# A change to a kernel

A Trainium2 kernel in raw Bass. Each change is traced through the code before it is run; then its result is given, and at the end why.

## The inputs

From the reference program:

~~~python
D_MODEL = 1024
BATCH = 1
SEQ = 256
DEPTH = 2
CTX_LEN = 256
GRID_W = 64
EPS = 1e-6
N_MOD = 9
D_FF = 2816
FNET_GROUPS = 4
FNET_GROUP_DIM = 128
FNET_DIM = FNET_GROUPS * FNET_GROUP_DIM
NA_HEADS = 8
NA_HEAD_DIM = 64
NA_DIM = NA_HEADS * NA_HEAD_DIM
NA_KH = 8
NA_KW = 16
AB_IN_DIM = FNET_DIM + 3 * NA_DIM
AB_OUT_DIM = FNET_DIM + NA_DIM
MLA_HEADS = 8
MLA_NOPE = 128
MLA_ROPE = 64
MLA_V = 128
MLA_Q_RANK = 384
MLA_KV_RANK = 128
MLA_IN_DIM = MLA_Q_RANK + MLA_KV_RANK + MLA_ROPE
ROPE_BASE = 10000.0
Q_BLOCK = 128
N_EVEN = (DEPTH + 1) // 2
N_ODD = DEPTH // 2
DEPTH_2 = 1
ATTN_GROUPS = ((128, 1), (512, 4), (2048, 16))
N_ATTN_GROUPS = 3
HEADS_PER_GROUP = 8
HEAD_DIM_A = 64
ATTN_GROUP_WIDTH = HEADS_PER_GROUP * HEAD_DIM_A
ATTN_QKV_WIDTH = N_ATTN_GROUPS * ATTN_GROUP_WIDTH
DN_HEADS = 8
DN_HEAD_DIM = 128
DN_WIDTH = DN_HEADS * DN_HEAD_DIM
CONV_WIDTH = 4
CHUNK = 64
N_EXPERT_GROUPS = 4
EXPERTS_PER_GROUP = 4
N_EXPERTS = N_EXPERT_GROUPS * EXPERTS_PER_GROUP
def setup_inputs(seed=0):
    out = dict(first_inputs(seed))
    for name, value in second_inputs(seed + 1).items():
        if name != "x":
            out[name + "_2"] = value
    return out
def setup_inputs(seed=0):
    import zlib
    import numpy as np
    out = dict(_drawn_inputs(seed))
    spreads = {}
    factors = {'norm_g': 3.672,
     'ab_rpb': 8.0,
     'mla_g_q': 8.0,
     'mla_g_kv': 8.0,
     'q_norm_2': 5.176,
     'k_norm_2': 8.0,
     'dn_out_norm_2': 2.88,
     'b_router_group_2': 5.364,
     'b_router_expert_2': 8.0,
     'norm_ple_2': 18.278}
    for name, (base, spread) in spreads.items():
        noise = np.random.default_rng([zlib.crc32(name.encode()), seed]).standard_normal(out[name].shape)
        drawn = base * np.exp(spread * noise) if base else spread * noise
        out[name] = __import__('jax').numpy.asarray(drawn.astype(out[name].dtype))
    for name, factor in factors.items():
        out[name] = (out[name] * factor).astype(out[name].dtype)
    return out
~~~

## The kernel

This version passes the check below. Parts that the changes do not touch are left out, as marked.

~~~python
from contextlib import ExitStack, contextmanager
import numpy as np
import concourse.bass as bass
from concourse import mybir
F32 = mybir.dt.float32
F32R = mybir.dt.float32r
ALU = mybir.AluOpType
ACT = mybir.ActivationFunctionType
AX = mybir.AxisListType
P = 128
D = 1024
KT = D // P
SEQ = 256
TOK = 2 * SEQ
QT = SEQ // P
# ... lines 16 to 19 left out
EPS = 1e-6
NEG = -1e30
UNIT = 8 * P
SLOTS = 4
LOOK = 3
GATES_FIRST = 8
FIRST_GROUP = 3
NA_SCALE = 64 ** -0.5
MLA_SCALE = 192 ** -0.5
# ... lines 29 to 47 left out
FIRST, COUNT, READS = {}, {}, {}
_u, _r = 0, (1, 1, 1, 1)
for _name, _n, _, _g in STREAM:
    FIRST[_name], COUNT[_name], READS[_name] = _u, _n, _r
# ... lines 52 to 63 left out
    if stage not in POSITION:
# ... lines 65 to 73 left out
    for name, n, _, _ in STREAM:
# ... lines 75 to 97 left out
PLAN = load_plan()
# ... lines 99 to 122 left out
        for (t, per), s in zip(tallies, starts):
            t.base, t.k = i * per + s, 0
        yield i
        for t, per in tallies:
            assert t.k == per, (t.k, per)
    for (t, per), s in zip(tallies, starts):
        t.base, t.k = s + n * per, 0
def host_constants():
# ... lines 131 to 142 left out
    inv = 10000.0 ** (-np.arange(0, 32, 2, dtype=np.float32) / 32)
# ... lines 144 to 152 left out
    rope = np.concatenate([rot2, np.tile(np.cos(ang).T, (2, 1)), np.tile(np.sin(ang).T, (2, 1))], 1)
    t, k = np.arange(SEQ)[:, None], np.arange(SEQ)[None, :]
    ok = [(k <= t) & ((t - k) % dil == 0) & (t - k <= win) for win, dil in ((128, 1), (512, 4), (2048, 16))]
    add = [np.where(o, 0.0, NEG) for o in ok]
    by_residue = n.reshape(P, 2).T.reshape(-1)
    add = [a[by_residue][:, by_residue] for a in add]
# ... lines 159 to 178 left out
def chunk_maker(inputs):
# ... lines 180 to 182 left out
    def units(w):
        return np.ascontiguousarray(fm(w)).reshape(w.shape[1] // P, P, -1)
# ... lines 185 to 193 left out
    def down(w):
        a = fm(w)
        n, _, kt, _ = a.shape
        per = -(-kt // 8)
# ... lines 198 to 202 left out
    def pack(w, per):
        a = fm(w)
        n, _, kt, _ = a.shape
# ... lines 206 to 214 left out
    ab, ml = f["ab_w_in"][0], f["mla_w_in"][0]
    rope_w = ml[:, 512:]
    uq = f["mla_w_uq"][0].reshape(384, 8, 192)
    uq = np.concatenate([uq[:, :, :128].reshape(384, 1024), uq[:, :, 128:].reshape(384, 512)], 1)
    eg = f["w_expert_gate_2"][0].reshape(16, D, 256).transpose(1, 0, 2).reshape(D, 4096)
# ... lines 220 to 226 stand in the diff
        "b_z": units(w_in[:, 7680:8704]), "b_gates": units(w_in[:, 8720:8720 + 10 * P]),
        "b_late": units(w_in[:, 8720 + 10 * P:]),
        "branch_a": pack(f["w_branch_a_2"][0], 2), "branch_b": units(f["w_branch_b_2"][0]),
# ... lines 230 to 239 left out
def host_inputs(inputs):
    f = {k: np.asarray(v) for k, v in inputs.items()}
    cols = lambda v: v.reshape(-1, P).T
    feat = lambda a: a.T.reshape(-1, P, a.shape[0]).transpose(1, 0, 2)
    rows = lambda v: np.broadcast_to(v.reshape(1, -1), (P, v.size))
    cond = np.stack([cols(f["c"][0]), cols(f["c_ctx"])], 2).reshape(P, -1)
# ... lines 246 to 257 left out
    bias = np.where(inside, f["ab_rpb"][0][:, ri, ci], np.float32(NEG))
    bias = bias.reshape(8, QT, P, SEQ).transpose(2, 0, 1, 3)
# ... lines 260 to 268 left out
def build_program(nc, dram, out, last_phase="ple"):
    ctx = ExitStack()
    phases = PHASES[:PHASES.index(last_phase) + 1]
    with ctx:
        def sb(name, shape, dt=F32):
# ... lines 274 to 281 left out
        raw = [raw_all[:, s * UNIT:(s + 1) * UNIT] for s in range(SLOTS)]
        whi = [sb(f"whi{s}", [P, UNIT], F32R) for s in range(SLOTS)]
        wlo = [sb(f"wlo{s}", [P, UNIT], F32R) for s in range(SLOTS)]
        H = KT * TOK
# ... lines 286 to 296 left out
        gbuf = [sb(f"gbuf{j}", [P, TOK]) for j in range(2)]
        std = [sb(f"std{j}", [P, TOK]) for j in range(2)]
        sqb = gbuf
# ... lines 300 to 304 left out
        cond = sb("cond", [P, KT, 32])
        same_row = sb("same_row", [P, 2])
        eps, zero = sb("eps", [P, 1]), sb("zero", [P, 1])
        small = sb("small", [P, 512])
        ident, ones = base[:, 0:P], base[:, P:2 * P]
# ... lines 310 to 314 left out
        def W(at, *shape):
            n = int(np.prod(shape))
            return view(work[:, at:at + n], shape)
        def R(at, *shape):
            n = int(np.prod(shape))
            return view(a_all[:, at:at + n], shape)
# ... lines 321 to 326 left out
        h_hi, h_lo = (view(h_all[:, j * H:(j + 1) * H], (KT, TOK)) for j in range(2))
# ... lines 328 to 343 left out
        def P_(name):
            a, b = PCOL[name]
            return par[:, a:b]
        lin = ctx.enter_context(nc.psum_tensor("lin", [P, 4, 512], F32))
        pair = [ctx.enter_context(nc.psum_tensor(f"pair{j}", [P, 2, 512], F32)) for j in range(2)]
        norm_bank = pair[1][:, 1]
# ... lines 350 to 356 left out
        units_done = sem("units_done")
        lin_read = [sem(f"lin_read{b}") for b in range(4)]
# ... lines 359 to 361 left out
        def S(name):
            if name not in made:
                made[name] = sem(name)
            return made[name]
        A_U, A_Q, A_K, A_V = (j * 2048 for j in range(4))
        A_DFT, A_BIAS, A_FV, A_P, A_PT, A_OSB = 8192, 9472, 13568, 14592, 16128, 17664
        M_CQ, M_CKV, M_KR, M_QR = 0, 768, 1280, 1792
        M_CQH, M_CQL, M_CKH, M_CKL = 2816, 3584, 4352, 4864
        M_KRR, M_QRR, M_QN, M_KN, M_V, M_P, M_PT, M_ROPE, M_OSB = (
# ... lines 371 to 397 left out
        def softmax_items(kind):
            items = []
            for qt in range(QT):
                q0 = qt * P
                for h in range(8):
                    half, t2 = slice(64 * (h % 2), 64 * (h % 2) + 64), h // 2
                    if kind == "window":
                        q, k, v = W(A_Q, 4, TOK), W(A_K, 4, TOK), W(A_V, 4, 512)
                        bias = W(A_BIAS, 8, QT * SEQ)[:, h, qt * SEQ:(qt + 1) * SEQ]
# ... lines 407 to 433 left out
        def softmax_groups(kind):
            out = []
            for g in range(4):
# ... lines 437 to 441 left out
                if kind == "mla":
                    out.append((128, h_hi[:, 4 * hb:4 * hb + 4, t], h_lo[:, 4 * hb:4 * hb + 4, t]))
                if kind == "banded":
# ... lines 445 to 458 stand in the diff
            return std[t % 4 // 2][:, SEQ * (t % 2):SEQ * (t % 2 + 1)]
        def out_square(n):
            return (std[0], std[1], gbuf[0], gbuf[1])[n][:, :]
# ... lines 462 to 482 left out
        NORMS = {
# ... lines 484 to 508 left out
        def width(stage, j):
            return 6 * P if stage.startswith("down") and j % 3 == 2 else SIZES[stage]
# ... lines 511 to 518 left out
        inv, inv_t, lower = W(D_T, 16, P), W(D_TT, 16, P), W(D_A, 16, P)
        attn_t = W(D_AT, 16, P)
        new_v, state, mixed = W(D_A, 16, P), W(D_T, 8, P), W(D_T + 1024, 8, P)
        LEVELS = 7
        ROUNDS = 4 * LEVELS
# ... lines 524 to 530 stand in the diff
            return (2 * r + c // 2, c % 2) if r < 4 else (4 * (r - 4) + c, 0)
        q1_bank, new_t_bank, new_bank = pair[0][:, 0], pair[0][:, 1], pair[1][:, 0]
# ... lines 533 to 878 left out
        def _(pool):
# ... lines 880 to 899 left out
        def _(act):
            own = Tally(act_own)
            item = [0]
            group = [0]
            squares = [0]
            def done_here(ins):
                act.wait_ge(act_own, own.inc(ins))
            def norm_root(ph):
                n, cols, src = NORMS[ph]
                for k in range(KT if src == "load" else KT - 1):
# ... lines 910 to 912 left out
                    else:
# ... lines 914 to 917 left out
                        act.wait_ge(lin_read[k % 4], READS[src][k % 4] + k // 4 + 1)
                    for dst, gain in squares_for(ph):
                        scale = 1.0 if gain is None else gain[:, k:k + 1]
# ... lines 921 to 930 left out
                act.activation(rstd, inv_mean, ACT.Sqrt).then_inc(S("rstd_ready"), 1)
            def norm_high(ph):
                n, cols, _ = NORMS[ph]
                for k in range(KT):
                    act.wait_ge(S("h_scaled"), 8 * n + k + 1)
                    for s in range(cols // SEQ):
                        t = slice(s * SEQ, (s + 1) * SEQ)
# ... lines 938 to 943 stand in the diff
                        if k + 2 < 8:
# ... lines 945 to 947 left out
            def first_high(j):
                act.wait_ge(raw_loaded[j], 16)
                act.activation(whi[j][:, :], raw[j], ACT.Copy).then_inc(S("first_high"), 1)
# ... lines 951 to 956 left out
            def copy_out(stage, cols, place, func=ACT.Copy, scale=1.0, wait=None):
                def one(i, j):
                    b = j % 4
                    act.wait_ge(units_done, i * 4 + FIRST[stage] + j + 1)
                    act.activation(place(i * 4 + j), lin[:, b, 0:cols], func, scale=scale).then_inc(lin_read[b], 1)
# ... lines 962 to 993 left out
            def wide_turn(stage, i, last):
                for p in range(2):
# ... lines 996 to 998 left out
                    act.activation(right_copy(p, 0), lin[:, g, SEQ:TOK], ACT.Copy).then_inc(S("right_copied"), 1)
                    wide_high(stage, i, g + 3, last)
                    act.wait_ge(lin_read[g], i + READS[stage][g] + 1)
                    act.activation(gbuf[p][:, 0:SEQ], gbuf[p][:, 0:SEQ], ACT.Silu).then_inc(S("wide_gate"), 1)
                    wide_high(stage, i, g + 4, last)
                    act.wait_ge(units_done, i * 4 + FIRST[stage] + g + 2)
                    act.activation(right_copy(p, 1), lin[:, g + 1, SEQ:TOK], ACT.Copy).then_inc(S("right_copied"), 1)
            def wide_high(stage, i, j, last):
# ... lines 1007 to 1010 left out
                slot, loads, _ = PLAN[stage, j]
                act.wait_ge(raw_loaded[slot], (i + loads) * 16)
                act.wait_ge(units_done, i * 4 + (u0 - SLOTS + 1))
                act.activation(whi[u0 % SLOTS][:, :], raw[slot][:, :], ACT.Copy).then_inc(S("wide_high"), 1)
            def copy_modulations(n):
                act.wait_ge(pairs_done, 8 * n)
# ... lines 1017 to 1050 stand in the diff
                N, n0, g0 = len(items), item[0], item[0] // 4
                lead = LEAD if beside else 0
# ... lines 1053 to 1094 left out
            def compact_root(kind):
                tiles_, inv = COMPACT[kind]
# ... lines 1097 to 1099 left out
            def cast_high(stage, n):
                u = FIRST[stage] + n
# ... lines 1102 to 1108 stand in the diff
                    act.activation(conv_out(n), conv_y(n), ACT.Tanh).then_inc(S("conv_tanh"), 1)
                if part == "early":
                    cast_high(*(("b_conv", n + LOOK) if n + LOOK < 24 else ("b_z", n + LOOK - 24)))
                if part == "middle":
                    act.wait_ge(units_done, FIRST["b_conv"] + n + 1)
                    if n >= 4:
                        act.wait_ge(S("conv_final"), n - 3)
                    act.activation(conv_y(n), conv_bank(n), ACT.Copy, scale=conv_taps[:, n, 3:4]).then_inc(S("conv_first"), 1)
# ... lines 1117 to 1120 left out
                if part == "late" and 0 <= n - 2 < 16:
# ... lines 1122 to 1125 left out
                    act.activation(compact_square(t), conv_out(t), ACT.Square).then_inc(S("delta_sq"), 1)
                if part == "late" and n == 18:
                    compact_root("delta")
            def high_part(groups, g, g0):
                kind, (dv, hi, _) = groups[g]
# ... lines 1131 to 1137 stand in the diff
            first_high(1)
            copy_block(1)
            for ph in phases:
# ... lines 1141 to 1146 left out
                if ph == "mixer_a":
                    for n in range(12):
                        act.wait_ge(units_done, FIRST["ab_uqk"] + n + 1)
                        act.activation(W(A_U, 12, TOK)[:, n], lin[:, n % 4], ACT.Copy,
                                       scale=NA_SCALE if n // 4 == 1 else 1.0).then_inc(lin_read[n % 4], 1)
                    for b in range(4):
                        act.wait_ge(units_done, FIRST["ab_v"] + 4)
                        act.activation(W(A_V, 4, 512)[:, b], lin[:, b], ACT.Copy).then_inc(lin_read[b], 1)
                    for n in range(8):
                        act.wait_ge(S("dft_inner"), n + 1)
                        if n >= 2:
                            act.wait_ge(S("dft_outer"), n - 1)
# ... lines 1159 to 1176 stand in the diff
                    for n in range(8):
                        act.wait_ge(units_done, FIRST["mla_uv"] + n // 4 + 1)
                        act.activation(W(M_V, 4, 1024)[:, n % 4, (n // 4) * 512:(n // 4 + 1) * 512], lin[:, n % 4],
                                       ACT.Copy).then_inc(lin_read[n % 4], 1)
                    softmaxes("mla")
                if ph == "attn_b":
                    for t in range(24):
                        src = by_residue(lin[:, t % 4, 0:SEQ])
                        act.wait_ge(units_done, FIRST["b_qk"] + t + 1)
                        if t >= 4:
                            act.wait_ge(S("qk_summed"), t // 4)
                        act.activation(view(compact_square(t), (2, P)), src, ACT.Square).then_inc(S("qk_sq"), 1)
                        act.activation(W(B_QK, 24, 2, P)[:, t], src, ACT.Copy).then_inc(lin_read[t % 4], 1)
                    compact_root("qk")
                    act.wait_ge(S("ba_full"), 1)
                    act.activation(ba_copy, ba_wide, ACT.Copy).then_inc(S("ba_copied"), 1)
# ... lines 1193 to 1222 left out
        def _(dve):
            own = Tally(vec)
            item, group = [0], [0]
            def link(ins):
                dve.wait_ge(vec, own.inc(ins))
            def split(stage, i, j):
                bs = body(stage)
                j, i = j % bs, i + j // bs
                u0 = FIRST[stage] + j
                u, s, n = i * bs + u0, u0 % SLOTS, width(stage, j)
                if isinstance(i, int):
                    slot, loads, _ = PLAN[stage, i * bs + j]
                else:
                    slot, loads, _ = PLAN[stage, j]
                    assert all(PLAN[stage, k][:2] == (slot, loads + k // SLOTS - j // SLOTS) for k in range(j, COUNT[stage], bs))
                    loads = i * (bs // SLOTS) + loads
                r = raw[slot]
                dve.wait_ge(raw_loaded[slot], loads * 16)
                if not isinstance(u, int) or u >= SLOTS:
                    dve.wait_ge(units_done, u - SLOTS + 1)
                if stage in WIDE_FROM and (not isinstance(i, int) or high_count(stage, i, j) > 0):
                    dve.wait_ge(S("wide_high"), high_count(stage, i, j) + WIDE_CASTS[stage])
                elif isinstance(i, int) and (stage, i * bs + j) in HIGH_MADE:
                    dve.wait_ge(S("high_made"), HIGH_MADE[stage, i * bs + j])
                else:
                    link(dve.tensor_copy(whi[s][:, 0:n], r[:, 0:n]))
                dve.tensor_tensor(wlo[s][:, 0:n], r[:, 0:n], whi[s][:, 0:n].bitcast(F32), ALU.subtract)\
                    .then_inc(weights_split, 1)
# ... lines 1251 to 1258 left out
            def through(stage, turn=None):
                bs, n = body(stage), COUNT[stage]
                whole, rest = divmod(n, bs)
                def one(i, j, last):
                    if stage == "up0" and i == j == 0:
                        pass
                    elif last:
                        split_ahead(stage, i * bs + j)
                    else:
                        split(stage, i, j + LOOK)
                    if turn:
                        turn(i, j)
                    if isinstance(i, int) and group_after(stage, i * bs + j - 2) is not None:
                        take_modulations(group_after(stage, i * bs + j - 2))
                loops = whole - 1 if rest == 0 else whole - (1 if rest < LOOK else 0)
                if loops >= 2 and stage not in POSITION:
                    with counted(dve, 0, loops, (own, per_turn(stage, turn))) as i:
                        for j in range(bs):
                            one(i, j, False)
                else:
                    loops = 0
                for i in range(loops, whole + (rest > 0)):
                    for j in range(bs if i < whole else rest):
                        one(i, j, True)
# ... lines 1283 to 1285 left out
            def parts(hi, lo, src, sem_):
                link(dve.tensor_copy(hi, src))
                dve.tensor_tensor(lo, src, hi.bitcast(F32), ALU.subtract).then_inc(sem_, 1)
# ... lines 1289 to 1422 left out
            def add_to_x(stage, j_unit, d, scale_of, cols):
# ... lines 1424 to 1444 left out
                if d == KT - 1:
                    dve.wait_ge(lin_read[b], READS[stage][b] + d // 4 + 1)
                    last_square(stage, cols)
            def down(stage, cols, layer=None, m=None):
                per = COUNT[stage] // KT
# ... lines 1450 to 1455 left out
            def out_stage(stage, cols, layer=None, m=None, ahead=0):
                for j in range(KT):
                    if j >= ahead:
# ... lines 1459 to 1476 stand in the diff
                lead = LEAD if beside else 0
                def maximum(t):
                    kind, (_, cols, mask, _) = items[t]
                    dve.wait_ge(S("scores_full"), n0 + t + 1)
                    if mask is None:
                        dve.tensor_reduce(neg_max(n0 + t), score_bank(kind, t)[:, 0:cols], AX.X, ALU.max, negate=True)\
                            .then_inc(S("max_ready"), 1)
                    else:
                        if t >= 3:
                            dve.wait_ge(S("exp_ready"), n0 + t - 2)
                        dve.tensor_tensor_reduce(W(B_SC, 3, 512)[:, t % 3, 0:cols], score_bank(kind, t)[:, 0:cols], mask,
                                                 -NA_SCALE, -NEG, ALU.add, ALU.min, neg_max(n0 + t))\
# ... lines 1489 to 1494 stand in the diff
                    for half in range(2):
                        if 0 <= 2 * u + half < N:
                            maximum(2 * u + half)
                        if half and u >= 4 and u % 2 == 0:
                            scale_group(groups, (u - 4) // 2, n0, g0)
                        if aside:
                            aside(2 * (u + lead) + half, "middle")
                            aside(2 * (u + lead) + half, "late")
                    if u >= 5 and u % 2:
                        low_part(groups, (u - 5) // 2, g0)
                low_part(groups, N // 4 - 1, g0)
                item[0] += N
            def invert_sums(g, n0, g0):
                dve.wait_ge(S("exp_ready"), n0 + 4 * g + 4)
                dve.reciprocal(inverse_sums(g0 + g), group_sums(g0 + g)).then_inc(S("sums_inverted"), 1)
# ... lines 1510 to 1523 left out
            def compact_scale(kind, n):
                at, gain = compact_pair(kind, n)
# ... lines 1526 to 1553 left out
            def conv_final(n):
                dve.wait_ge(S("conv_tanh"), n + 1)
                dve.scalar_tensor_tensor(conv_out(n), conv_out(n), 1.0, conv_y(n), ALU.add, ALU.mult).then_inc(S("conv_final"), 1)
            def low_part(groups, g, g0):
                kind, (dv, hi, lo) = groups[g]
                dve.wait_ge(S("o_hi"), g0 + g + 1)
                dve.tensor_tensor(lo, out_tiles(kind, dv, g), hi.bitcast(F32), ALU.subtract).then_inc(S("ot_done"), 1)
# ... lines 1561 to 1564 left out
            link(dve.memset(eps[:, :], EPS))
# ... lines 1566 to 1575 stand in the diff
                dve.wait_ge(S("ada_turned"), n)
                src = pair[0][:, 1].rearrange("p (c g r) -> p g c r", c=4, g=4)[:, :, :, 0:2]
                dst = mods[:, 16 * n:16 * n + 16, :]
                dve.tensor_copy(dst.rearrange("p (g c) s -> p g c s", g=4), src).then_inc(S("mods_copied"), 1)
# ... lines 1580 to 1616 left out
            for ph in phases:
# ... lines 1618 to 1623 left out
                if ph == "mixer_a":
# ... lines 1625 to 1627 left out
                    for b in range(4):
                        dve.wait_ge(lin_read[b], READS["ab_v end"][b])
                    for n in range(8):
# ... lines 1631 to 1633 left out
                        parts(h_hi[:, g, t], h_lo[:, g, t], pair[1][:, n % 2, 0:SEQ], S("dft_outer_read"))
                    softmaxes("window", "context")
# ... lines 1636 to 1664 stand in the diff
                    dve.wait_ge(S("w_small_in"), 16)
                    for at, w_at, n in ((0, 0, 16), (256, 128, 20)):
# ... lines 1667 to 1734 left out
        def _(pe):
# ... lines 1736 to 1739 left out
            def bank_free(stage, b, nth):
                pe.wait_ge(lin_read[b], nth + READS[stage][b])
            def stationary(out_, slot, cols, hi, lo, start, stop, norm_of=None):
                for n, c in enumerate(cols):
                    if norm_of:
                        pe.wait_ge(S("h_ready"), 8 * NORMS[norm_of][0] + n + 1)
                    a, b = whi[slot][:, c * P:(c + 1) * P], wlo[slot][:, c * P:(c + 1) * P]
                    pe.matmul(out_, a, hi[n], start=start and n == 0, stop=False)
                    pe.matmul(out_, a, lo[n], start=False, stop=False)
                    ins = pe.matmul(out_, b, hi[n], start=False, stop=stop and n == len(cols) - 1)
                return ins
# ... lines 1751 to 1767 left out
            def norm(ph):
                n, cols, src = NORMS[ph]
                nt = cols // P
                squares = squares_for(ph)
# ... lines 1772 to 1801 left out
            def keep_busy(stage, times):
                slot = ready(stage, 0, 0)
                bank_free(stage, 0, 0)
                for _ in range(times):
                    pe.matmul(lin[:, 0], whi[slot][:, 0:P], whi[slot][:, 0:512], start=True, stop=True)
# ... lines 1807 to 1812 stand in the diff
                    for j, slot in enumerate(slots):
# ... lines 1814 to 1824 stand in the diff
                        beside(k)
            def panels(stage, cols, norm_of=None, beside=None, between=None, behind=None):
# ... lines 1827 to 1858 left out
            def tiles(v, cols):
                return [v[:, k, 0:cols] for k in range(KT)]
# ... lines 1861 to 1905 left out
            def ffn(up, down_, cols, beside=None, between=None, behind=None):
# ... lines 1907 to 1909 left out
                per = COUNT[down_] // KT
# ... lines 1911 to 1931 left out
                else:
# ... lines 1933 to 1952 stand in the diff
                N, n0, g0 = len(items), item[0], item[0] // 4
                lead = LEAD if beside else 0
# ... lines 1955 to 2114 left out
            def small_turn(out_, copied, select, n):
                for tt in range(QT):
                    ins = pe.matmul(out_[:, tt * n:(tt + 1) * n], copied[:, tt * P:(tt + 1) * P], select, start=tt == 0, stop=tt == QT - 1)
# ... lines 2118 to 2125 stand in the diff
            turn_block(1)
            sum_block(2)
            for ph in phases:
# ... lines 2129 to 2133 left out
                if ph == "mixer_a":
# ... lines 2135 to 2172 left out
                    pe.wait_ge(S("bias_in"), 16)
                    pe.wait_ge(S("dft_outer_read"), 8)
# ... lines 2175 to 2188 stand in the diff
                        for half in range(2):
                            n = 2 * j + half
# ... lines 2191 to 2197 stand in the diff
                        bank_free("mla_uk", n % 4, n // 4)
# ... lines 2199 to 2204 stand in the diff
                        bank_free("mla_uv", n % 4, n // 4)
                        t = slice((n % 4) * P, (n % 4 + 1) * P)
# ... lines 2207 to 2221 stand in the diff
                if ph == "attn_b":
                    def qk_squares(n):
# ... lines 2224 to 2407 left out
~~~

## The check

Each version is built for the chip and then run in the instruction-level simulator with its race detector on. The run must end, and the outputs must be finite and agree with the reference within bounds. A version can fail by a data race, a semaphore race, a deadlock, NaN or inf, wrong values, a read of memory that it has not written, or a refusal by the build. The simulator fills memory that was never written with NaN and refuses most reads of bytes that still belong to an earlier tile. The race detector takes semaphore waits and drains, with what follows from them, as order. Queue order serves between TensorE's matmuls and transposes, except in the row-tile case below; on another engine it does not order a compute instruction's write after an earlier compute instruction's read, whatever the distance. It also counts as data races, when nothing orders them, two engines on one PSUM bank and 32-partition quadrant, reads included; two matmuls from different row tiles of one tiling mode into one bank and quadrant; and two Pool instructions in which different Q7 cores both read or both write the same 16 partitions, the cores being counted from each operand's start partition. A wait on an engine's compute instruction covers its earlier compute instructions. Most reads of SBUF or PSUM bytes last written under another tensor's name are refused, padding included.

## Change 1, to the kernel above

~~~diff
--- before.py
+++ after.py
@@ -220,7 +220,7 @@
     eu = f["w_expert_up_2"][0].reshape(16, D, 256).transpose(1, 0, 2).reshape(D, 4096)
     out = {
         "ab_uqk": units(ab[:, :1536]), "ab_v": moving(ab[:, 1536:]), "ab_out": units(f["ab_w_out"][0]),
-        "mla_in": units(np.concatenate([ml, rope_w], 1)),
+        "mla_in": units(np.concatenate([ml[:, 384:512], rope_w, rope_w, ml[:, :384]], 1)),
         "mla_uq": pack(uq, 2), "mla_uk": pack(f["mla_w_uk"][0], 4), "mla_uv": moving(f["mla_w_uv"][0], 512, 1),
         "mla_o": units(f["mla_w_o"][0]),
         "b_qk": units(w_in[:, :3072]), "b_v": moving(w_in[:, 3072:4608]), "b_conv": units(w_in[:, 4608:7680]),
@@ -445,14 +445,11 @@
                     hi, lo = (o[:, 2 * hb:2 * hb + 2].rearrange("p k (j r) -> p k j r", r=2)[:, :, :, qt] for o in (oa_hi, oa_lo))
                     out.append((64, hi, lo))
             return out
-        def group_norms(kind):
-            items = []
-            if kind == "mla":
-                cq, ck = W(M_CQ, 3, SEQ), W(M_CKV, TOK)
-                items.append(([cq[:, k] for k in range(3)], ones, 1 / 384,
-                              [(cq[:, k], P_("g_q")[:, k:k + 1], cq[:, k]) for k in range(3)]))
-                items.append(([ck], ones, 1 / 128, [(ck, P_("g_kv"), ck)]))
-            return items
+        latent_sums = pair[1][:, 0, 8:14]
+        latent_mean, latent_inv, latent_rstd = small[:, 192:198], small[:, 198:204], small[:, 204:210]
+        q_row_bank, q_row = pair[0][:, 0, 0:SEQ], std[1][:, 0:SEQ]
+        def rotated_bank(r):
+            return pair[0][:, (r + 1) % 2, 0:SEQ]
         SPREAD = 3072
         COMPACT = {"qk": (24, 1 / 64), "delta": (16, 1.0), "out": (8, 1 / 128)}
         def compact_square(t):
@@ -524,7 +521,7 @@
         ROUND_UNITS = [("b_gates", n) for n in range(10)] + [("branch_a", n) for n in range(4)]
         assert 2 * len(ROUND_UNITS) == ROUNDS
         TURNS = 6
-        BY_ACT = ([("b_conv", n) for n in range(LOOK, 24)] + [("b_z", n) for n in range(8)]
+        BY_ACT = ([("mla_in", 3), ("mla_in", 4)] + [("mla_uq", n) for n in range(2, 6)] + [("b_conv", n) for n in range(LOOK, 24)] + [("b_z", n) for n in range(8)]
                   + [("branch_b", n) for n in range(8)] + [("b_out", n) for n in range(LOOK + 1)])
         HIGH_MADE = {unit: n + 1 for n, unit in enumerate(BY_ACT)}
         def turned_head(r, c):
@@ -938,6 +935,8 @@
                         ins = act.activation(h_hi[:, k, t], W(0, KT, TOK)[:, k, t], ACT.Identity,
                                              bias=norm_shift(n, k, s))
                     ins.then_inc(S("h_hi_ready"), 1)
+                    if ph == "mla" and k == 2:
+                        cast_high("mla_in", 3)
                     if ph == "ffn0":
                         if k == 0:
                             first_high(2)
@@ -1017,34 +1016,6 @@
                 if n > 1:
                     act.wait_ge(S("ada_turned"), n - 1)
                 act.activation(ada_row[:, :], pair[0][:, 0], ACT.Copy).then_inc(S("ada_copied"), 1)
-            def group_norm(kind):
-                items = group_norms(kind)
-                buf = {}
-                def square(n):
-                    for src in items[n][0]:
-                        q = squares[0]
-                        if q >= 2:
-                            act.wait_ge(S("group_summed"), q - 1)
-                        act.activation(sqb[q % 2][:, 0:src.shape[1]], src, ACT.Square).then_inc(S("group_sq"), 1)
-                        squares[0] += 1
-                def root(n):
-                    sources, _, inv, _ = items[n]
-                    cols = sources[0].shape[1]
-                    g = group[0]
-                    act.wait_ge(S("group_summed"), buf[n])
-                    if g >= 2:
-                        act.wait_ge(S("group_done"), g - 1)
-                    else:
-                        act.wait_ge(S("h_ready"), 8 * NORMS["mla"][0] + 8)
-                    act.activation(std[g % 2][:, 0:cols], pair[1][:, g % 2, 0:cols], ACT.Sqrt, scale=inv, bias=eps[:, :])\
-                        .then_inc(S("group_std"), 1)
-                    group[0] += 1
-                for n in range(len(items) + 1):
-                    if n < len(items):
-                        square(n)
-                        buf[n] = squares[0]
-                    if n:
-                        root(n - 1)
             def softmaxes(*kinds, beside=None):
                 items = [(k, i) for k in kinds for i in softmax_items(k)]
                 groups = [(k, i) for k in kinds for i in softmax_groups(k)]
@@ -1102,7 +1073,8 @@
                 slot, loads, _ = PLAN[stage, n]
                 act.wait_ge(raw_loaded[slot], loads * 16)
                 act.wait_ge(units_done, u - SLOTS + 1)
-                act.activation(whi[u % SLOTS][:, :], raw[slot][:, :], ACT.Copy).then_inc(S("high_made"), 1)
+                c = slice(0, width(stage, n))
+                act.activation(whi[u % SLOTS][:, c], raw[slot][:, c], ACT.Copy).then_inc(S("high_made"), 1)
             def conv_beside(n, part):
                 def tanh(n):
                     act.wait_ge(lin_read[n % 4], n // 4 + READS["b_conv"][n % 4] + 1)
@@ -1131,7 +1103,7 @@
                 act.wait_ge(S("o_scaled"), g0 + g + 1)
                 act.activation(hi, out_tiles(kind, dv, g), ACT.Copy).then_inc(S("o_hi"), 1)
             act.wait_ge(S("params_in"), 32)
-            act.wait_ge(S("cond_cleared"), 1)
+            act.wait_ge(S("tables_made"), 1)
             act.activation(cond[:, :, 0:2], view(P_("cond"), (KT, 2)), ACT.Silu).then_inc(S("cond_ready"), 1)
             norm_root("ffn0")
             first_high(0)
@@ -1159,18 +1131,31 @@
                         act.activation(W(A_FV, 2, 512)[:, n % 2], pair[0][:, n % 2], ACT.Copy).then_inc(S("dft_inner_read"), 1)
                     softmaxes("window", "context")
                 if ph == "mla":
-                    for j in range(5):
-                        act.wait_ge(units_done, FIRST["mla_in"] + j + 1)
-                        cols = SEQ if j < 3 else TOK
-                        dst = W(M_CQ, 3, SEQ)[:, j] if j < 3 else W(M_CKV if j == 3 else M_KR, TOK)
-                        act.activation(dst, lin[:, j % 4, 0:cols], ACT.Copy).then_inc(lin_read[j % 4], 1)
-                    act.wait_ge(lin_read[0], READS["mla_in end"][0])
-                    act.wait_ge(lin_read[3], READS["mla_in end"][3])
-                    group_norm("mla")
-                    for n in range(12):
-                        act.wait_ge(units_done, FIRST["mla_uq"] + n // 2 + 1)
-                        dst = W(M_QN, 8, SEQ)[:, n] if n < 8 else W(M_QR, 4, SEQ)[:, n - 8]
-                        act.activation(dst, lin[:, n % 4, 0:SEQ], ACT.Copy, scale=MLA_SCALE).then_inc(lin_read[n % 4], 1)
+                    act.wait_ge(units_done, FIRST["mla_in"] + 1)
+                    act.activation(gbuf[0][:, :], lin[:, 0], ACT.Square).then_inc(S("latent_squared"), 1)
+                    cast_high("mla_in", 4)
+                    act.activation(W(M_CKV, TOK), lin[:, 0], ACT.Copy).then_inc(lin_read[0], 1)
+                    act.wait_ge(units_done, FIRST["mla_in"] + 2)
+                    act.activation(W(M_KR, TOK), lin[:, 1], ACT.Copy).then_inc(lin_read[1], 1)
+                    for k in range(3):
+                        b = (2 + k) % 4
+                        act.wait_ge(units_done, FIRST["mla_in"] + 3 + k)
+                        act.activation(W(M_CQ, 3, SEQ)[:, k], lin[:, b, 0:SEQ], ACT.Square).then_inc(S("latent_squared"), 1)
+                        act.activation(R(M_CQH, 3, SEQ)[:, k], lin[:, b, 0:SEQ], ACT.Copy, scale=P_("g_q")[:, k:k + 1])\
+                            .then_inc(S("cq_hi"), 1)
+                        if k == 1:
+                            act.wait_ge(S("latent_mean"), 1)
+                            act.activation(latent_rstd[:, 2:6], latent_inv[:, 2:6], ACT.Sqrt).then_inc(S("latent_root"), 1)
+                    cast_high("mla_uq", 2)
+                    act.wait_ge(S("latent_mean"), 2)
+                    act.activation(latent_rstd[:, 0:2], latent_inv[:, 0:2], ACT.Sqrt).then_inc(S("latent_root"), 1)
+                    cast_high("mla_uq", 3)
+                    act.wait_ge(S("ckv_scaled"), 1)
+                    act.activation(R(M_CKH, TOK), W(M_CKV, TOK), ACT.Copy).then_inc(S("latent_copied"), 1)
+                    act.wait_ge(S("latent_rows"), 2)
+                    act.activation(q_row, q_row_bank, ACT.Copy, scale=MLA_SCALE).then_inc(S("latent_copied"), 1)
+                    cast_high("mla_uq", 4)
+                    cast_high("mla_uq", 5)
                     for n in range(8):
                         act.wait_ge(units_done, FIRST["mla_uk"] + n // 4 + 1)
                         act.activation(W(M_KN, 8, TOK)[:, n], lin[:, n % 4], ACT.Copy).then_inc(lin_read[n % 4], 1)
@@ -1459,18 +1444,7 @@
                         split_ahead(stage, j)
                     add_to_x(stage, FIRST[stage] + j, j,
                              (lambda d, s: mod(layer, m, d, s)) if layer is not None else None, cols)
-            def group_norm(kind):
-                for sources, _, _, outs in group_norms(kind):
-                    cols = sources[0].shape[1]
-                    g = group[0]
-                    dve.wait_ge(S("group_std"), g + 1)
-                    r = std[g % 2][:, 0:cols]
-                    link(dve.reciprocal(r, r))
-                    for src, gain, dst in outs:
-                        ins = dve.scalar_tensor_tensor(dst, src, gain, r, ALU.mult, ALU.mult)
-                    ins.then_inc(S("group_done"), 1)
-                    group[0] += 1
-            def softmaxes(*kinds, beside=None):
+            def softmaxes(*kinds, beside=None, between=None):
                 items = [(k, i) for k in kinds for i in softmax_items(k)]
                 groups = [(k, i) for k in kinds for i in softmax_groups(k)]
                 N, n0, g0 = len(items), item[0], item[0] // 4
@@ -1489,6 +1463,8 @@
                             .then_inc(S("max_ready"), 1)
                 for u in range(-lead, N // 2 + 3):
                     aside = beside if u + lead < STEPS_BESIDE else None
+                    if between:
+                        between(u)
                     if u >= 3 and u % 2:
                         if (u - 3) // 2 < N // 4:
                             invert_sums((u - 3) // 2, n0, g0)
@@ -1566,10 +1542,10 @@
             for b in range(4):
                 dve.sem_inc(lin_read[b], 1)
             dve.sem_inc(inner_ready, 2)
-            dve.memset(cond[:, :, :], 0.0).then_inc(S("cond_cleared"), 1)
-            dve.memset(pair[0][:, 0], 0.0).then_inc(S("sums_cleared"), 1)
+            dve.memset(cond[:, :, :], 0.0).then_inc(S("tables_made"), 1)
+            dve.memset(pair[0][:, 0], 0.0).then_inc(S("tables_made"), 1)
             dve.tensor_reduce(same_row[:, :], ident.rearrange("p (g r) -> p r g", g=4)[:, 0:2], AX.X, ALU.add)\
-                .then_inc(S("row_made"), 1)
+                .then_inc(S("tables_made"), 1)
             MADE_OF = {0: ([(0, 0)], []), 1: ([], [(0, 2)]), 2: ([(0, 1)], []), 3: ([(0, 2)], []), 4: ([], [(0, 8)]),
                        5: ([(1, 0)], [(1, 2)]), 6: ([(1, 1)], []), 7: ([], []), 8: ([(1, 2)], [(1, 8)])}
             def take_modulations(n):
@@ -1636,29 +1612,60 @@
                     out_stage("ab_out", TOK, 0, 5)
                 if ph == "mla":
                     norm(ph)
-                    through("mla_in")
-                    group_norm("mla")
-                    dve.wait_ge(S("group_done"), 2)
-                    parts(R(M_CQH, 768), R(M_CQL, 768), W(M_CQ, 768), S("latents_ready"))
-                    parts(R(M_CKH, 512), R(M_CKL, 512), W(M_CKV, 512), S("latents_ready"))
-                    through("mla_uq")
-                    through("mla_uk")
-                    through("mla_uv")
-                    dve.wait_ge(S("rope_in"), 16)
-                    rope = W(M_ROPE, 640)
-                    cos, sin = rope[:, P:P + SEQ], rope[:, P + SEQ:P + 2 * SEQ]
-                    for b in range(4):
-                        dve.wait_ge(lin_read[b], READS["mla_uq end"][b])
-                    link(dve.tensor_copy(W(M_KRR, TOK)[:, SEQ:TOK], W(M_KR, TOK)[:, SEQ:TOK]))
-                    for n in range(5):
-                        src = W(M_QR, 4, SEQ)[:, n] if n < 4 else W(M_KR, TOK)[:, 0:SEQ]
-                        dst = W(M_QRR, 4, SEQ)[:, n] if n < 4 else W(M_KRR, TOK)[:, 0:SEQ]
-                        dve.wait_ge(S("rotated"), n + 1)
-                        link(dve.tensor_tensor(dst, pair[0][:, n % 2, 0:SEQ], sin, ALU.mult))
+                    def latent_mean_of(c, per, nth):
+                        dve.wait_ge(S("latent_summed"), nth)
+                        link(dve.tensor_scalar(latent_mean[:, c], latent_sums[:, c], 1 / per, EPS, ALU.mult, ALU.add))
+                        dve.reciprocal(latent_inv[:, c], latent_mean[:, c]).then_inc(S("latent_mean"), 1)
+                    def latent_low(k):
+                        b = (2 + k) % 4
+                        dve.wait_ge(S("cq_hi"), k + 1)
+                        dve.scalar_tensor_tensor(R(M_CQL, 3, SEQ)[:, k], lin[:, b, 0:SEQ], P_("g_q")[:, k:k + 1],
+                                                 R(M_CQH, 3, SEQ)[:, k].bitcast(F32), ALU.mult, ALU.subtract).then_inc(lin_read[b], 1)
+                    def queries(n):
+                        dve.wait_ge(units_done, FIRST["mla_uq"] + n // 2 + 1)
+                        to = W(M_QN, 8, SEQ)[:, n] if n < 8 else W(M_QR, 4, SEQ)[:, n - 8]
+                        dve.tensor_tensor(to, lin[:, n % 4, 0:SEQ], q_row, ALU.mult).then_inc(lin_read[n % 4], 1)
+                    def rotate(r):
+                        rope = W(M_ROPE, 640)
+                        cos, sin = rope[:, P:P + SEQ], rope[:, P + SEQ:P + 2 * SEQ]
+                        src = W(M_QR, 4, SEQ)[:, r - 1] if r else W(M_KR, TOK)[:, 0:SEQ]
+                        to = W(M_QRR, 4, SEQ)[:, r - 1] if r else W(M_KRR, TOK)[:, 0:SEQ]
+                        dve.wait_ge(S("rotated"), r + 1)
+                        link(dve.tensor_tensor(to, rotated_bank(r), sin, ALU.mult))
                         dve.tensor_tensor(src, src, cos, ALU.mult).then_inc(S("rotated_read"), 1)
-                        dve.wait_ge(S("rotated_read"), n + 1)
-                        dve.tensor_tensor(dst, dst, src, ALU.add).then_inc(S("rope_done"), 1)
-                    softmaxes("mla")
+                        dve.wait_ge(S("rotated_read"), r + 1)
+                        dve.tensor_tensor(to, to, src, ALU.add).then_inc(S("rope_done"), 1)
+                    split("mla_in", 0, 3)
+                    split("mla_in", 0, 4)
+                    latent_low(0)
+                    latent_mean_of(slice(2, 6), 128, 1)
+                    split("mla_uq", 0, 0)
+                    latent_low(1)
+                    split("mla_uq", 0, 1)
+                    latent_low(2)
+                    latent_mean_of(slice(0, 2), 384, 2)
+                    split("mla_uq", 0, 2)
+                    dve.wait_ge(S("latent_rows"), 1)
+                    dve.scalar_tensor_tensor(W(M_CKV, TOK), W(M_CKV, TOK), P_("g_kv"), norm_bank, ALU.mult, ALU.mult)\
+                        .then_inc(S("ckv_scaled"), 1)
+                    dve.wait_ge(S("latent_copied"), 2)
+                    following = [("mla_uq", 3), ("mla_uq", 4), ("mla_uq", 5), ("mla_uk", 0), ("mla_uk", 1), ("mla_uv", 0)]
+                    for n in range(12):
+                        queries(n)
+                        if n == 0:
+                            dve.tensor_tensor(R(M_CKL, TOK), W(M_CKV, TOK), R(M_CKH, TOK).bitcast(F32), ALU.subtract)\
+                                .then_inc(S("latents_ready"), 1)
+                        if n == 5:
+                            dve.wait_ge(S("rope_in"), 16)
+                            link(dve.tensor_copy(W(M_KRR, TOK)[:, SEQ:TOK], W(M_KR, TOK)[:, SEQ:TOK]))
+                            rotate(0)
+                        if n % 2:
+                            split(following[n // 2][0], 0, following[n // 2][1])
+                    rotate(1)
+                    split("mla_uv", 0, 1)
+                    for r in (2, 3, 4):
+                        rotate(r)
+                    softmaxes("mla", between=lambda u: split("mla_o", 0, u - 1) if 1 <= u <= LOOK else None)
                     out_stage("mla_o", SEQ, 1, 5)
                 if ph == "attn_b":
                     norm(ph)
@@ -1807,6 +1814,7 @@
             def first_group(stage, cols, norm_of, beside=None):
                 n = NORMS[norm_of][0]
                 slots = [(FIRST[stage] + j) % SLOTS for j in range(FIRST_GROUP)]
+                widths = cols if isinstance(cols, tuple) else (cols,) * FIRST_GROUP
                 for k in range(KT):
                     c = slice(k * P, (k + 1) * P)
                     pe.wait_ge(S("h_hi_ready"), 8 * n + k + 1)
@@ -1814,11 +1822,11 @@
                         if k == 0:
                             ready(stage, 0, j)
                             bank_free(stage, j, 0)
-                        pe.matmul(lin[:, j, 0:cols], whi[slot][:, c], h_hi[:, k, 0:cols], start=k == 0, stop=False)
-                        pe.matmul(lin[:, j, 0:cols], wlo[slot][:, c], h_hi[:, k, 0:cols], start=False, stop=False)
+                        pe.matmul(lin[:, j, 0:widths[j]], whi[slot][:, c], h_hi[:, k, 0:widths[j]], start=k == 0, stop=False)
+                        pe.matmul(lin[:, j, 0:widths[j]], wlo[slot][:, c], h_hi[:, k, 0:widths[j]], start=False, stop=False)
                     pe.wait_ge(S("h_ready"), 8 * n + k + 1)
                     for j, slot in enumerate(slots):
-                        ins = pe.matmul(lin[:, j, 0:cols], whi[slot][:, c], h_lo[:, k, 0:cols], start=False, stop=k == KT - 1)
+                        ins = pe.matmul(lin[:, j, 0:widths[j]], whi[slot][:, c], h_lo[:, k, 0:widths[j]], start=False, stop=k == KT - 1)
                         if k == KT - 1:
                             ins.then_inc(units_done, 1)
                     if beside:
@@ -1933,20 +1941,6 @@
                     with pe.Fori(0, 2) as i:
                         four(i)
             NORM_OF = {"up0": "ffn0", "up1": "ffn1", "up2": "ffn2", "up3": "ffn3", "exp_up": "moe"}
-            def group_norm(kind):
-                items = group_norms(kind)
-                for sources, mat, _, _ in items:
-                    g = group[0]
-                    cols = sources[0].shape[1]
-                    if g >= 2:
-                        pe.wait_ge(S("group_std"), g - 1)
-                    for n, src in enumerate(sources):
-                        q = squares[0]
-                        pe.wait_ge(S("group_sq"), q + 1)
-                        pe.matmul(pair[1][:, g % 2, 0:cols], mat, sqb[q % 2][:, 0:cols], start=n == 0,
-                                  stop=n == len(sources) - 1).then_inc(S("group_summed"), 1)
-                        squares[0] += 1
-                    group[0] += 1
             def softmaxes(*kinds, beside=None):
                 items = [(k, i) for k in kinds for i in softmax_items(k)]
                 groups = [(k, i) for k in kinds for i in softmax_groups(k)]
@@ -2118,8 +2112,7 @@
                 return ins
             pe.wait_ge(S("cond_ready"), 1)
             pe.wait_ge(S("params_in"), 32)
-            pe.wait_ge(S("sums_cleared"), 1)
-            pe.wait_ge(S("row_made"), 1)
+            pe.wait_ge(S("tables_made"), 3)
             sum_block(0)
             norm("ffn0")
             sum_block(1)
@@ -2175,14 +2168,38 @@
                     softmaxes("window", "context")
                     panels("ab_out", TOK)
                 if ph == "mla":
-                    first_group("mla_in", SEQ, ph)
-                    for j in (3, 4):
+                    def latent_unit(j):
                         slot = ready("mla_in", 0, j)
                         bank_free("mla_in", j % 4, j // 4)
-                        stationary(lin[:, j % 4], slot, range(KT), tiles(h_hi, TOK), tiles(h_lo, TOK), True, True)\
+                        stationary(lin[:, j % 4, 0:SEQ], slot, range(KT), tiles(h_hi, SEQ), tiles(h_lo, SEQ), True, True)\
                             .then_inc(units_done, 1)
-                    group_norm("mla")
-                    pe.wait_ge(S("latents_ready"), 2)
+                    def latent_rows(bank, c0, n):
+                        for c in range(n):
+                            ins = pe.matmul(bank[:, c * P:(c + 1) * P], latent_rstd[:, c0 + c:c0 + c + 1].to_broadcast([P, P]), ident,
+                                            start=True, stop=True)
+                        return ins
+                    def rotate(r):
+                        src = W(M_QR, 4, SEQ)[:, r - 1] if r else W(M_KR, TOK)[:, 0:SEQ]
+                        if r >= 2:
+                            pe.wait_ge(S("rotated_read"), r - 1)
+                        pe.matmul(rotated_bank(r), W(M_ROPE, 640)[:, 0:P], src, start=True, stop=True).then_inc(S("rotated"), 1)
+                    first_group("mla_in", (TOK, TOK, SEQ), ph)
+                    latent_unit(3)
+                    pe.wait_ge(S("latent_squared"), 1)
+                    for c in range(4):
+                        ins = pe.matmul(latent_sums[:, 2 + c:3 + c], gbuf[0][:, c * P:(c + 1) * P], ones[:, 0:1], start=c == 0, stop=c == 3)
+                    ins.then_inc(S("latent_summed"), 1)
+                    latent_unit(4)
+                    pe.wait_ge(S("latent_root"), 1)
+                    latent_rows(norm_bank, 2, 4).then_inc(S("latent_rows"), 1)
+                    for k in range(3):
+                        pe.wait_ge(S("latent_squared"), k + 2)
+                        for c in range(2):
+                            ins = pe.matmul(latent_sums[:, c:c + 1], W(M_CQ, 3, SEQ)[:, k, c * P:(c + 1) * P], ones[:, 0:1],
+                                            start=k == c == 0, stop=(k, c) == (2, 1))
+                    ins.then_inc(S("latent_summed"), 1)
+                    for b in (2, 3, 0):
+                        bank_free("mla_uq", b, 0)
                     cq = [[R(at, 3, SEQ)[:, k] for k in range(3)] for at in (M_CQH, M_CQL)]
                     for j in range(6):
                         slot = ready("mla_uq", 0, j)
@@ -2191,7 +2208,14 @@
                             bank_free("mla_uq", n % 4, n // 4)
                             ins = stationary(lin[:, n % 4, 0:SEQ], slot, range(3 * half, 3 * half + 3), cq[0], cq[1], True, True)
                         ins.then_inc(units_done, 1)
+                        if j == 0:
+                            pe.wait_ge(S("latent_root"), 2)
+                            latent_rows(q_row_bank, 0, 2).then_inc(S("latent_rows"), 1)
+                        if j == 1:
+                            pe.wait_ge(S("rope_in"), 16)
+                            rotate(0)
                     ck = [R(at, TOK) for at in (M_CKH, M_CKL)]
+                    pe.wait_ge(S("latents_ready"), 1)
                     for n in range(8):
                         if n % 4 == 0:
                             slot = ready("mla_uk", 0, n // 4)
@@ -2199,6 +2223,8 @@
                         ins = stationary(lin[:, n % 4], slot, [n % 4], [ck[0]], [ck[1]], True, True)
                         if n % 4 == 3:
                             ins.then_inc(units_done, 1)
+                        if n % 2:
+                            rotate(1 + n // 2)
                     for n in range(8):
                         if n % 4 == 0:
                             slot = ready("mla_uv", 0, n // 4)
@@ -2207,15 +2233,8 @@
                         ins = streamed(lin[:, n % 4], slot, 0, 512, ck[0][:, t], ck[1][:, t], True, True)
                         if n % 4 == 3:
                             ins.then_inc(units_done, 1)
-                    pe.wait_ge(S("rope_in"), 16)
                     for b in range(4):
                         pe.wait_ge(lin_read[b], READS["mla_uv end"][b])
-                    for n in range(5):
-                        src = W(M_QR, 4, SEQ)[:, n] if n < 4 else W(M_KR, TOK)[:, 0:SEQ]
-                        if n >= 2:
-                            pe.wait_ge(S("rotated_read"), n - 1)
-                        pe.matmul(pair[0][:, n % 2, 0:SEQ], W(M_ROPE, 640)[:, 0:P], src, start=True, stop=True)\
-                            .then_inc(S("rotated"), 1)
                     pe.wait_ge(S("rope_done"), 5)
                     softmaxes("mla")
                     panels("mla_o", SEQ)
~~~

### Trace

1. Inventory, in diff order.
- `mla_in` packing: unit 0 is ckv, unit 1 is rope twice, units 2-4 are cq.
- `group_norms` goes. New names are `latent_sums` (pair[1] bank 0, columns 8:14), `small[:,192:210]`, `q_row_bank` (pair[0] bank 0), `q_row` (std[1]) and `rotated_bank`.
- `BY_ACT` gains six units. `norm_high` casts mla_in 3 at k == 2. `cast_high` is cut to `width`.
- ACT, DVE and PE lose `group_norm`. Three start semaphores become `tables_made`.
- The mla phase is rewritten on ACT, DVE and PE. DVE `softmaxes` gains `between`. `first_group` gains per-unit widths.

2. Packing: 128+64+64+384 = 640 columns, five units as before. Widths (TOK, TOK, SEQ), then SEQ for units 3 and 4, match ckv and rope over 512 tokens and cq over 256. `norm_high` loops over all `cols//SEQ` segments before `h_hi_ready`, and the old units 3 and 4 already read TOK columns.

3. `HIGH_MADE`: mla_in 3, 4 become 1, 2; mla_uq 2..5 become 3..6. ACT program order is mla_in 3 (norm_high), mla_in 4, uq 2, 3, 4, 5, the same. With u = FIRST+3, `units_done >= u - SLOTS + 1` asks only for FIRST, all earlier units. `c = slice(0, width(...))` matches the `n` that `split` subtracts; uq is 6 tiles, 768 columns.

4. Can `tables_made` be met by a wrong increment? All three come from DVE in order, the cond memset first. ACT's wait for 1 means that memset and PE's wait for 3 means all. One engine makes them, and a wait covers its earlier instructions.

5. Split order on DVE: mla_in 3, 4, uq 0, 1, 2; then `following` at odd n gives uq 3, 4, 5, uk 0, 1, uv 0; then uv 1; then mla_o 0..2 at u = 1..3; then `out_stage` does j+LOOK. No unit is missed or doubled. With no `beside`, lead is 0, so u passes 1..3. `panels("mla_o")` follows the softmaxes, so the late splits hold nothing up.

6. Liveness, first part. PE `first_group` raises units_done to FIRST+3. ACT squares lin 0 into gbuf[0], casts mla_in 4 (needs FIRST+1), and copies CKV and KR. DVE splits 3 and 4 on high_made 1 and 2. PE unit 3 runs, sums ckv after latent_squared 1, then runs unit 4 after ACT's `lin_read[0]`. PE waits for latent_root 1. ACT in k = 1 waits for latent_mean 1. DVE reaches it after `latent_low(0)` (cq_hi 1) and latent_summed 1, both already given. No cycle here.

7. Second part. ACT k = 2 gives latent_squared 4 and cq_hi 3, so PE's waits k+2 = 2, 3, 4 are met. DVE does uq 0, low 1, uq 1, low 2, mean 2, then split uq 2 on high_made 3, which ACT casts before waiting for latent_mean 2. ACT's cast of uq 3 needs FIRST+5. `ckv_scaled` needs latent_rows 1, already issued. ACT then waits for latent_rows 2: PE gives it after uq unit 0 and latent_root 2. Casts uq 4 and 5 need uq 0 and uq 1 done, which no DVE query blocks, since n = 0..3 use four banks free after mla_in.

8. Third part. Query n = 4 needs PE unit 2 with bank 0 freed by query 0. Split uk 0 at n = 7 asks FIRST+8, uk 1 FIRST+9, uv 0 FIRST+10, uv 1 FIRST+11, the last being uq 5, already consumed. PE uk waits for latents_ready 1, made at n = 0. Rotations 2, 3, 4 wait for rotated_read 1, 2, 3; DVE gives 1 at n = 5, 2 after query 11, 3 after split uv 1. That split does not wait on uk. The chain ends.

9. PSUM flags. ckv sums: start only at c == 0, then three other columns with bits clear, which overwrite. q sums: start at k == c == 0 clears the whole bank, column 1 overwrites, k = 1, 2 accumulate. This is the idiom the Trainium skill gives in its PSUM page: `first_mm` once in the bank, disjoint columns after. Does the second clear disturb unread ckv sums? PE has waited for latent_root 1, which follows latent_mean 1 and hence the DVE read; the bank is not shared at that time.

10. Bank sharing elsewhere. Bank 2 of lin: ACT squares and copies, then DVE reads after cq_hi. Bank 0: unit 4 is written after the ACT copy, which covers the Square before it. norm_bank: rows written after PE passed h_ready 8; read on latent_rows 1. pair[0] bank 0: `rotate(1)` has no wait of its own, yet PE has passed `bank_free("mla_uk", 0, 0)`, which needs query 8, and DVE waited for latent_copied 2 before any query. Rotations 0, 2, 4 use bank 1 with rotated_read between them.

11. lin_read increments now come from ACT and DVE. On bank 1: ACT unit 1, PE waits, query 1 by DVE. On bank 0: ACT, PE, DVE low 2, PE, queries 0, 4, 8, PE, ACT uk. Each crossing passes a PE wait, so no wait can be met by another increment. Counts per bank are unchanged: mla_in 2, 1, 1, 1 and uq 3 each.

12. Reads of moved data. CQH/CQL: the waits on banks 2, 3, 0 imply all three `latent_low`, each after its cq_hi. QR r-1: `rotate(1)` follows bank 0 free, `rotate(2)` bank 1, `rotate(3)` bank 2, `rotate(4)` bank 3, covering queries 8..11. DVE's own read of QR is ordered through `rotated`. KR: PE passed bank 1 free at n = 1, before units_done of uq 0, so DVE's KRR copy is ordered too. W(0..) bytes reused by CQ squares were read by norm before h_ready 8 and by ACT before h_hi_ready. gbuf[0] served the earlier ffn gates on ACT and DVE, before units_done; std[1] has no earlier use.

13. Do KRR and QRR, now written earlier, overlap live bytes? The M_KRR tuple is left out, as are the rope load's gate and other users of `small[:,192:210]`; these stay undecided. Names in `a_all` and `work` are unchanged.

14. Values. `lhsT.T @ rhs` with the squares stationary and one column of ones gives per-token sums; a broadcast rstd against ident gives out[m,n] = rstd[n]. Means use 1/384 and 1/128 plus EPS, then reciprocal and Sqrt. g_q goes into the latent, rstd and MLA_SCALE into the query rows, g_kv and rstd into CKV. The result equals the old normalisation up to rounding.

15. Legality. Each DVE op takes one PSUM tensor. ACT Copy with a pointer scale is used by conv_first. Sqrt avoids Rsqrt. Removed semaphore names number seven and new ones nine, a small growth whose total cannot be formed.

16. Weighing: no fault follows from the printed lines. The riskiest new access is `rotate(1)` into the bank ACT reads as `q_row_bank`; `dve.wait_ge(S("latent_copied"), 2)` before the queries closes it. The forecast is a pass, with the left-out addresses and the rope gate as residual doubt.

Verdict before the run: it passes the check (chance of passing: 77 in 100).

### Result

The version passed the check. It also gave the right result on a Trainium2 chip.

## Why change 1 passed

A near version deadlocked:

~~~text
DeadlockException: Deadlock detected!
simulate(): machine quiescent with 60 timeline(s) still parked — deadlock:
  core 0 I-1196: parked on SemWait { wait: SyncWait { sync_type: semaphore, id: 119, ant_name: Some("lin_read3"), wait_mode: sem_ge_imm, wait_value: Some(69), wait_reg: None }, receive_overhead_ns: 8 }
  core 0 I-13641: parked on SemWait { wait: SyncWait { sync_type: semaphore, id: 144, ant_name: Some("h_hi_ready"), wait_mode: sem_ge_imm, wait_value: Some(38), wait_reg: None }, receive_overhead_ns: 29 }
~~~

From that version to this one:

~~~diff
--- before.py
+++ after.py
@@ -936,6 +936,6 @@
                                              bias=norm_shift(n, k, s))
                     ins.then_inc(S("h_hi_ready"), 1)
-                    if ph == "mla" and k in (2, 4):
-                        cast_high("mla_in", 2 + k // 2)
+                    if ph == "mla" and k == 2:
+                        cast_high("mla_in", 3)
                     if ph == "ffn0":
                         if k == 0:
@@ -1134,4 +1134,5 @@
                     act.wait_ge(units_done, FIRST["mla_in"] + 1)
                     act.activation(gbuf[0][:, :], lin[:, 0], ACT.Square).then_inc(S("latent_squared"), 1)
+                    cast_high("mla_in", 4)
                     act.activation(W(M_CKV, TOK), lin[:, 0], ACT.Copy).then_inc(lin_read[0], 1)
                     act.wait_ge(units_done, FIRST["mla_in"] + 2)
~~~

The tightest place is where ACT casts the high parts of `mla_in`. `cast_high` waits with `act.wait_ge(units_done, u - SLOTS + 1)`. With SLOTS = 4, unit 3 asks for `FIRST["mla_in"]`, all earlier stages, so it can sit inside `norm_high` at `if ph == "mla" and k == 2:`. Unit 4 asks for `FIRST["mla_in"] + 1`, a finished first unit of this same stage. `first_group` adds to `units_done` only at `k == KT - 1`, after waiting for `h_hi_ready` at every k. So unit 4 must be cast after all eight `h_hi_ready` increments. Here `cast_high("mla_in", 4)` stands after `act.wait_ge(units_done, FIRST["mla_in"] + 1)`, which is its own condition.

The near version cast unit 4 at k = 4, inside `norm_high`. ACT gave `h_hi_ready` for k = 4 and then stopped for `units_done`, while PE needed k = 5. The message fits: 38 = 8·4 + 5 + 1, the wait for k = 5 at norm index 4. That I-13641 is PE's wait in `first_group`, and that the `lin_read3` wait at 69 is downstream, is likely; the message names neither engine. The rule comes from the code: a wait for a stage's unit cannot precede what that unit needs from the same queue.

The trace in hindsight. The forecast was right. Step 3 (mla_in 3 asks only for FIRST) and step 6 (mla_in 4 needs FIRST+1, cast after `first_group`) decided it, though step 16 named a different place, `rotate(1)`, as riskiest. One false wording: step 15, "Each DVE op takes one PSUM tensor"; the `M_CKL` subtract takes none, as does the reciprocal into `latent_inv`. The pass settles step 13's doubt over the left-out M_KRR addresses and `small[:,192:210]` for this check. Steps 12 and 13 rested partly on left-out lines.

To carry over. When a cast that waits on `units_done` is moved into a loop that feeds the matmuls, work out the value it waits for: if it counts a unit of the stage being fed, it must come after the last increment that unit needs.
